# A change to a kernel

A Trainium2 kernel in raw Bass. Each change is traced through the code before it is run; then its result is given, and at the end why.

## The inputs

From the reference program:

~~~python
D_MODEL = 1024
BATCH = 1
SEQ = 256
DEPTH = 2
GRID_W = 64
CTX_LEN = 256
CHUNK = 128
ROWS_PER_CHUNK = CHUNK // GRID_W
A_GROUPS = 4
A_DIM = 128
A_WIDTH = A_GROUPS * A_DIM
B_HEADS = 4
B_DIM = 128
B_WIDTH = B_HEADS * B_DIM
MIX_WIDTH = A_WIDTH + B_WIDTH
REC_HEADS = 8
REC_DK = 128
REC_DV = 128
REC_WIDTH = REC_HEADS * REC_DV
SCAN_CHUNK = 64
D_FF = 2816
N_EXPERTS = 8
TOP_K = 2
D_EXPERT = 3584
EPS = 1e-6
F_FLOOR = 1e-30
kernel_name = 'hybrid_fourier_gmlp_hgrn2_moe_dit'
_drawn_inputs = setup_inputs
def setup_inputs(seed: int = 0) -> dict:
    key = jax.random.key(seed)
    ks = jax.random.split(key, 24)
    n_even = (DEPTH + 1) // 2
    n_odd = DEPTH // 2
    def nrm(k, shape, scale):
        return jax.random.normal(k, shape, jnp.float32) * scale
    def gain(k, shape, noise=0.02):
        return 1.0 + nrm(k, shape, noise)
    return {
        'x': nrm(ks[0], (BATCH, SEQ, D_MODEL), 1.0),
        'c': nrm(ks[1], (BATCH, D_MODEL), 1.0),
        'ctx': nrm(ks[2], (BATCH, CTX_LEN, D_MODEL), 1.0),
        'c_ctx': nrm(ks[3], (D_MODEL,), 1.0),
        'w_ada': nrm(ks[4], (DEPTH, D_MODEL, 6 * D_MODEL), 0.5 * D_MODEL ** -0.5),
        'b_ada': nrm(ks[5], (DEPTH, 6 * D_MODEL), 0.02),
        'norm_mix': gain(ks[6], (DEPTH, D_MODEL)),
        'norm_ffn': gain(ks[7], (DEPTH, D_MODEL)),
        'norm_out': gain(ks[8], (D_MODEL,)),
        'w_in_even': nrm(ks[9], (n_even, D_MODEL, A_WIDTH + 2 * B_WIDTH), D_MODEL ** -0.5),
        'gmlp_w': nrm(ks[10], (n_even, B_HEADS, CHUNK, CHUNK), 0.5 * CHUNK ** -0.5),
        'gmlp_b': gain(ks[11], (n_even, B_HEADS, CHUNK)),
        'w_out_even': nrm(ks[12], (n_even, MIX_WIDTH, D_MODEL), MIX_WIDTH ** -0.5),
        'w_in_odd': nrm(ks[13], (n_odd, D_MODEL, 5 * REC_WIDTH), D_MODEL ** -0.5),
        'rec_lb': gain(ks[14], (n_odd, 2, REC_WIDTH), 0.1),
        'rec_norm': gain(ks[15], (n_odd, REC_WIDTH)),
        'w_out_odd': nrm(ks[16], (n_odd, REC_WIDTH, D_MODEL), REC_WIDTH ** -0.5),
        'ffn_w1': nrm(ks[17], (n_even, D_MODEL, D_FF), D_MODEL ** -0.5),
        'ffn_w3': nrm(ks[18], (n_even, D_MODEL, D_FF), D_MODEL ** -0.5),
        'ffn_w2': nrm(ks[19], (n_even, D_FF, D_MODEL), D_FF ** -0.5),
        'router_w': nrm(ks[20], (n_odd, D_MODEL, N_EXPERTS), D_MODEL ** -0.5),
        'moe_w1': nrm(ks[21], (n_odd, N_EXPERTS, D_MODEL, D_EXPERT), D_MODEL ** -0.5),
        'moe_w3': nrm(ks[22], (n_odd, N_EXPERTS, D_MODEL, D_EXPERT), D_MODEL ** -0.5),
        'moe_w2': nrm(ks[23], (n_odd, N_EXPERTS, D_EXPERT, D_MODEL), D_EXPERT ** -0.5),
    }
def setup_inputs(seed=0):
    import zlib
    import numpy as np
    out = dict(_drawn_inputs(seed))
    spreads = {}
    factors = {'ctx': 8.0,
     'c_ctx': 8.0,
     'norm_mix': 6.547,
     'norm_ffn': 10.754,
     'norm_out': 9.193,
     'gmlp_b': 6.526,
     'rec_norm': 25.106}
    for name, (base, spread) in spreads.items():
        noise = np.random.default_rng([zlib.crc32(name.encode()), seed]).standard_normal(out[name].shape)
        drawn = base * np.exp(spread * noise) if base else spread * noise
        out[name] = jnp.asarray(drawn.astype(out[name].dtype))
    for name, factor in factors.items():
        out[name] = (out[name] * factor).astype(out[name].dtype)
    return out
~~~

## The kernel

This version passes the check below. Parts that the changes do not touch are left out, as marked.

~~~python
from contextlib import ExitStack
import numpy as np
import concourse.bass as bass
from concourse import mybir
F32 = mybir.dt.float32
F32R = mybir.dt.float32r
U8 = mybir.dt.uint8
U32 = mybir.dt.uint32
I32 = mybir.dt.int32
ALU = mybir.AluOpType
ACT = mybir.ActivationFunctionType
AX = mybir.AxisListType
P = 128
D = 1024
KT = D // P
N_LAT = 256
N_CTX = 256
NT = N_LAT + N_CTX
# ... lines 19 to 23 left out
HG = 2
NG = HEADS // HG
G_UNITS = 10
# ... lines 27 to 34 left out
BANK = 512
UNIT = 1024
R = 6
LEAD = 5
FF_COLS = 256
FF_IT = D_FF // FF_COLS
# ... lines 41 to 43 left out
UP_UNITS = CB * 8
EXP_UNITS = UP_UNITS + EXP_KT
U_IN_EVEN = 0
U_OUT_EVEN = U_IN_EVEN + 12
U_FFN = U_OUT_EVEN + 8
U_IN_ODD = U_FFN + FF_IT * 6
U_OUT_ODD = U_IN_ODD + 40
U_MOE = U_OUT_ODD + 8
C_ID, C_ONE, C_IOTA, C_TRI, C_SEL = 0, 128, 256, 384, 512
# ... lines 53 to 64 left out
V_C, V_CC, V_NMIX, V_NFFN, V_NOUT, V_LB, V_RNORM, V_ROWS = 0, 8, 16, 32, 48, 56, 72, 80
SH_M, SC_M, G_M, SH_F, SC_F, G_F = range(6)
# ... lines 67 to 69 left out
MASK_F = 4096
VEC_ROWS, B_ROWS = 12544, 12672
STATS = 13056
# ... lines 73 to 78 stand in the diff
G_LAT = HG * N_LAT
R_KF, R_T, R_KB, R_LF, R_LB, R_V, R_Q, R_G = (G_LAT * k for k in (0, 2, 4, 6, 8, 10, 12, 13))
R_SET = 14 * G_LAT
X_ACC, X_HID, X_SIL, X_Y, X_OUT = 0, 2048, 2560, 3072, 4096
SLOTS = 128
HALF = SLOTS // 2
X_G, X_SPR, X_YS, X_HS, X_SS = 4096, 4608, 5120, 5632, 5888
M_RING = 14
# ... lines 87 to 94 left out
FIXED = len(KINDS)
# ... lines 96 to 102 left out
W_KEY, W_SORT, W_ORD, W_CNT, W_CAP, W_SEL, W_PRE, W_PICK, W_OVER, W_TMP, W_LEFT, W_COMB = (
# ... lines 104 to 124 left out
UNITS = unit_order()
# ... lines 126 to 134 left out
def constants():
# ... lines 136 to 146 left out
    scale = 1.0 / np.sqrt(N_LAT * P)
# ... lines 148 to 159 left out
def build(nc, x, c, ctx_in, c_ctx, w_ada, b_ada, norm_mix, norm_ffn, norm_out, w_in_even, gmlp_wt, gmlp_b,
# ... lines 161 to 163 left out
    with es:
        def sb(name, shape, dt=F32):
            return es.enter_context(nc.sbuf_tensor(name, shape, dt))
        def sem(name):
            return es.enter_context(nc.semaphore(name))
# ... lines 169 to 171 left out
        xT = sb("xT", [P, KT, NT])
        h_hi = sb("h_hi", [P, KT * NT], F32R)
        h_lo = sb("h_lo", [P, KT * NT], F32R)
        s_hi = sb("s_hi", [P, 3072], F32R)
        s_lo = sb("s_lo", [P, 3072], F32R)
# ... lines 177 to 179 left out
        vT = sb("vT", [P, V_ROWS])
        bT = sb("bT", [P, 96])
        cond = sb("cond", [P, KT, 32])
        adaT = sb("adaT", [P, 2, 48, 2])
        coef = sb("coef", [P, KT, 2])
        lb = sb("lb", [P, 16])
# ... lines 186 to 191 stand in the diff
        rt_lo = sb("rt_lo", [P, KT * N_EXP], F32R)
        route = sb("route", [P, LT, 64])
        idx = sb("idx", [P, LT, 8], U32)
        rank = sb("rank", [P, LT, NO_COL + 1])
        comb = sb("comb", [P, LT, NO_COL + 1])
        trips = sb("trips", [P, T_EXPERT + NO_COL], I32)
# ... lines 198 to 207 left out
        ps = es.enter_context(nc.psum_tensor("ps", [P, 8, BANK], F32))
        ident = con[:, C_ID:C_ID + P]
        ones = con[:, C_ONE:C_ONE + P]
        iota = con[:, C_IOTA:C_IOTA + P]
        tri = con[:, C_TRI:C_TRI + P]
        def ar(at, n):
            return arena[:, at:at + n]
# ... lines 215 to 218 left out
        def hh(kt, a=0, b=NT):
            return h_hi[:, kt * NT + a:kt * NT + b]
        def hl(kt, a=0, b=NT):
            return h_lo[:, kt * NT + a:kt * NT + b]
# ... lines 223 to 227 left out
        hi_done, lo_done, pe_used = sem("hi_done"), sem("lo_done"), sem("pe_used")
# ... lines 229 to 231 left out
        cond_zero, cond_rdy, dve_seq = sem("cond_zero"), sem("cond_rdy"), sem("dve_seq")
        lb_dif, lb_exp = sem("lb_dif"), sem("lb_exp")
        ada_in = [sem(f"ada_in{k}") for k in range(A_SLOTS)]
# ... lines 235 to 240 stand in the diff
        dft_mm, dft_out, y_mm = sem("dft_mm"), sem("dft_out"), sem("y_mm")
        y32_done, yhi_done, ylo_done = sem("y32_done"), sem("yhi_done"), sem("ylo_done")
        resid = sem("resid")
        up_silu, hid_done = sem("up_silu"), sem("hid_done")
        hidhi, hidlo = sem("hidhi"), sem("hidlo")
# ... lines 246 to 317 left out
        def _(sp):
# ... lines 319 to 405 left out
            def moe_free(n):
# ... lines 407 to 411 left out
                else:
                    tau, part, v = UNITS[n - M_RING]
# ... lines 414 to 444 left out
        def _(pe):
            def three(dst, s_h, s_l, m_h, m_l, start, stop, **kw):
                pe.matmul(dst, s_h, m_h, start=start, stop=False, **kw)
                pe.matmul(dst, s_l, m_h, start=False, stop=False, **kw)
                return pe.matmul(dst, s_h, m_l, start=False, stop=stop, **kw)
            def unit(u, plus=0):
                pe.wait_ge(lo_done, plus + (u + 1))
                return w_hi[:, slot(u), :], w_lo[:, slot(u), :]
            def ada_unit(a, bank, start, stop):
                pe.wait_ge(ada_in[a % A_SLOTS], 16 * (a // A_SLOTS + 1))
                w = ada_slot(a)
                for j in range(4):
                    m = pe.matmul(ps[32 * j:32 * j + 32, bank, :], cond[:, a % KT, :], w[:, j * BANK:(j + 1) * BANK],
                                  start=start, stop=stop, skip_group_check=True)
                m.then_inc(ada_used, 1)
            def ada_pick(t, bank):
                pe.wait_ge(ada_row, t + 1)
                for q in range(4):
# ... lines 463 to 475 stand in the diff
            pe.transpose(ps[:, 0, 128:224], ar(B_ROWS, P)[0:96, :], con[0:96, C_ID:C_ID + 96]).then_inc(vec_tr, 1)
            pe.wait_ge(x_in, 16 * TT)
# ... lines 478 to 493 left out
            for blk, bank in ((0, 0), (1, 4)):
                for k in range(4):
                    hi, lo = unit(u)
# ... lines 497 to 514 left out
            for k in range(4):
                hi, lo = unit(u)
# ... lines 517 to 563 left out
            for h in range(B_H):
                for t in range(TT):
                    m = pe.matmul(ps[:, 4 + h, t * P:(t + 1) * P], ar(M_V + t * BANK + h * P, P),
                                  ar(M_GW + h * P, P), start=(t == 0), stop=False, skip_group_check=True)
                    m = pe.matmul(ps[:, 4 + h, t * P:(t + 1) * P], con[32:33, C_ONE:C_ONE + P],
                                  gb_row[:, h * P:(h + 1) * P], start=False, stop=(t == TT - 1),
# ... lines 570 to 600 stand in the diff
                    bank = 4 * (it % 2)
                    if it == 0:
                        pe.wait_ge(ada_done, 3)
                    if half == 1 and it < first + 2:
                        pe.wait_ge(resid, (12, 16)[it % 2])
                    elif it >= 2:
                        pe.wait_ge(hid_done, it - 1)
                    spare = 4 * ((it + 1) % 2)
                    for w in range(2):
                        if w == 1 and it in (2, 4, 8):
                            pe.wait_ge(ada_half, {2: 3, 4: 4, 8: 5}[it])
                        if w == 1 and it in (3, 5, 9):
                            pe.wait_ge(ada_row, {3: 4, 5: 5, 9: 6}[it])
                        if w == 1 and it in (4, 10):
                            pe.wait_ge(ada_done, {4: 4, 10: 6}[it])
                        for k in range(2):
                            hi, lo = unit(u)
                            for kk in range(4):
                                kt = 4 * k + kk
                                if it == 0 and w == 0:
                                    pe.wait_ge(h_done, KT + kt + 1)
# ... lines 622 to 625 left out
                            m.then_inc(pe_used, 1)
                            u += 1
                            if u - 1 - U_FFN in A_FFN:
# ... lines 629 to 631 left out
                                ada_unit(a, spare + 3, first_unit, w == 1 and k == 1)
                            if it in (3, 5, 9) and w == 1 and k == 0:
                                pe.wait_ge(hid_done, it)
                                ada_pick({3: 3, 5: 4, 9: 5}[it], spare + 2)
                last = first + count - 1
# ... lines 637 to 643 stand in the diff
                    for n in order:
                        if f == 0 and n == order[4]:
                            pe.wait_ge(hid_done, last + 1)
                        m = three(ps[:, n, :], hi[:, n * P:(n + 1) * P], lo[:, n * P:(n + 1) * P],
# ... lines 648 to 654 stand in the diff
                    if part == 0 and g > 0:
                        pe.wait_ge(v_rdy, g)
                    if part == 1 and g > 0:
                        pe.wait_ge(g_rdy, g)
                    if part == 2:
# ... lines 660 to 662 left out
                hi, lo = unit(U_IN_ODD + G_UNITS * g + k)
                for kk in range(4):
                    kt = 4 * half + kk
                    if g == 0 and part == 0:
                        pe.wait_ge(h_done, 2 * KT + kt + 1)
# ... lines 668 to 674 left out
                    for n in range(HG):
# ... lines 676 to 679 left out
                        else:
                            m = three(ps[:, part - 1, n * 256:(n + 1) * 256], hi[:, a:b], lo[:, a:b],
                                      hh(kt, 0, N_LAT), hl(kt, 0, N_LAT), kt == 0 and n == 0,
                                      kt == KT - 1 and n == HG - 1, skip_group_check=True)
                m.then_inc(pe_used, 1)
            def out_odd(k, blk):
                hi, lo = unit(U_OUT_ODD + 2 * k + blk)
# ... lines 687 to 700 stand in the diff
                if n == 0:
                    pe.wait_ge(b_rdy, g + 1)
                    if g > 0:
# ... lines 704 to 710 left out
                for seg in range(2):
                    for h in range(HG):
                        at = h * N_LAT + seg * P
                        dst = ps[:, 6 - n % 2, (seg * HG + h) * P:(seg * HG + h + 1) * P]
# ... lines 715 to 731 left out
            def outputs(g):
# ... lines 733 to 739 left out
                for h in range(HG):
                    dst = ps[:, 7, h * 256:(h + 1) * 256]
# ... lines 742 to 756 left out
            def diagonal(g):
# ... lines 758 to 762 left out
                for seg in range(2):
                    for h in range(HG):
                        dst = ps[:, 5, (seg * HG + h) * P:(seg * HG + h + 1) * P]
# ... lines 766 to 779 left out
            for g in range(-1, NG + 1):
                rec, end = 0 <= g < NG, g > 0
                for k in range(G_UNITS):
# ... lines 783 to 790 left out
                    if k == 3 and end:
                        pe.wait_ge(o_sq, g)
                        pe.matmul(ps[:, 7, :], ones, o_part(g - 1, 1), start=True, stop=True).then_inc(o_sum, 1)
# ... lines 794 to 801 left out
                    elif g < NG - 1:
                        project(g + 1, k)
                    elif g == NG - 1 and OUT_SLOT <= k < OUT_SLOT + 6:
# ... lines 805 to 811 stand in the diff
                for t in range(LT):
                    m = three(ps[:, 2 * t, 0:N_EXP], hh(kt, t * P, (t + 1) * P), hl(kt, t * P, (t + 1) * P),
                              rt_hi[:, kt * N_EXP:(kt + 1) * N_EXP], rt_lo[:, kt * N_EXP:(kt + 1) * N_EXP],
# ... lines 815 to 870 left out
            def scatter(kind, n, half, adds, last_s=None):
# ... lines 872 to 880 left out
                if kind == "s" and n == s_index(Q_TURN):
                    for k in range(4):
                        dst = ps[:, 6 + k // 2, k % 2 * 256:k % 2 * 256 + 256]
# ... lines 884 to 891 left out
                for k in range(4):
                    dst = ps[:, 6 + k // 2, k % 2 * 256:k % 2 * 256 + 256]
# ... lines 894 to 908 left out
            def spread_strips(q):
                for t in range(LT):
                    hot = onehot_s[:, t, q * QUART:(q + 1) * QUART].bitcast(F32)
                    for j in range(4):
                        pe.matmul(ps[j * QUART:(j + 1) * QUART, 7, t * P:(t + 1) * P], hot, ident, start=True, stop=True,
                                  skip_group_check=True)
# ... lines 915 to 920 left out
            def moe_turn(kind, tau, m, s, prev, adds, nxt):
# ... lines 922 to 929 left out
                def old_outputs(v):
                    if v in places:
                        x = places.index(v)
                        what, half = steps[x]
# ... lines 934 to 1033 left out
                for cb in range(CB):
                    if has_m:
                        pe.wait_ge(et_lo, m * CB + cb + 1)
                        for kt in range(4 * cb, 4 * cb + 4):
                            hi, lo = m_unit(UP_UNITS + kt)
# ... lines 1039 to 1084 left out
            last = adds_before(FIXED - 1) // 2
# ... lines 1086 to 1104 left out
        def _(act):
            split = [0]
            def hi(o):
# ... lines 1108 to 1110 left out
                else:
                    act.wait_ge(*moe_seen(M_ORDER[o - U_MOE]))
                    src = moe_slot(M_ORDER[o - U_MOE])
                if o >= R:
                    act.wait_ge(pe_used, o - R + 1)
                act.activation(w_hi[:, o % R, :], src, ACT.Copy).then_inc(hi_done, 1)
            def split_to(n):
                while split[0] < n:
                    hi(split[0])
                    split[0] += 1
            def ada_top(t, bank):
# ... lines 1122 to 1135 stand in the diff
                               ACT.Sqrt).then_inc(std_done, 1)
            def norm_hi(n, width):
                for kt in range(KT):
                    act.wait_ge(h32_done, KT * n + kt + 1)
                    act.activation(hh(kt, 0, width), ar(NORM_AT[n] + (3 + kt % 4) * NT, width),
                                   ACT.Copy).then_inc(hhi_done, 1)
                    if n == 0 and kt in (4, 6):
                        split_to(split[0] + 1)
            act.wait_ge(vec_out, 1)
            act.wait_ge(cond_zero, 1)
            for s in range(2):
                m = act.activation(cond[:, :, s], vT[:, V_C + s * KT:V_C + (s + 1) * KT], ACT.Silu)
            m.then_inc(cond_rdy, 1)
            act.wait_ge(lb_dif, 1)
            act.activation(lb[:, :], lb[:, :], ACT.Exp).then_inc(lb_exp, 1)
            for kt in range(KT):
# ... lines 1152 to 1158 stand in the diff
            act.activation(ar(ADA_ROW, BANK), ps[:, 1, :], ACT.Copy).then_inc(ada_row, 1)
            norm_hi(0, NT)
            split_to(U_IN_EVEN + 4 + LEAD)
            ada_top(1, 7)
            split_to(U_IN_EVEN + 8 + LEAD)
            act.wait_ge(pe_used, U_IN_EVEN + 8)
# ... lines 1165 to 1167 left out
            act.wait_ge(pe_used, U_IN_EVEN + 12)
            act.wait_ge(mask_rdy, 1)
            for n in range(4):
                act.activation(ar(M_V + n * BANK, BANK), ps[:, n, :], ACT.Gelu).then_inc(v_out, 1)
# ... lines 1172 to 1180 left out
            for g in range(4):
                act.wait_ge(y_mm, g + 1)
                act.activation(hh(g), ps[:, g, :], ACT.Copy).then_inc(yhi_done, 1)
# ... lines 1184 to 1193 stand in the diff
                act.activation(s_hi[:, f % 6 * NT:(f % 6 + 1) * NT], ar(F_HID + f * NT, NT), ACT.Copy).then_inc(hidhi, 1)
            u = U_FFN
            for first, count in FF_HALF:
                for it in range(first, first + count):
                    if it == first + count - 1:
                        act.wait_ge(hid_done, first + 2)
# ... lines 1200 to 1203 left out
                    act.wait_ge(pe_used, u)
# ... lines 1205 to 1208 left out
                    if it in (1, 3, 7):
                        ada_top({1: 3, 3: 4, 7: 5}[it], 4 * ((it + 1) % 2) + 3)
                act.wait_ge(hid_done, first + count)
# ... lines 1212 to 1223 stand in the diff
                    act.wait_ge(o_mm, p - 1)
                act.activation(by_head(base(p) + (R_LF, R_LB)[d]),
                               ps[:, 2 * d:2 * d + 2, :].rearrange("p h (s t) -> p h s t", s=2),
                               ACT.Copy).then_inc(z_out, 1)
            def gate_soft(p):
                for d in range(2):
                    act.wait_ge(z_abs, 2 * p + d + 1)
                    act.activation(gate_temp(p, d), gate_temp(p, d), ACT.Exp).then_inc(z_exp, 1)
                for d in range(2):
                    act.wait_ge(z_exp, 2 * p + d + 1)
                    act.activation(gate_temp(p, d), gate_temp(p, d), ACT.Ln, bias=1.0).then_inc(soft_rdy, 1)
# ... lines 1235 to 1259 left out
            for g in range(-1, NG + 1):
                p, rec, end, proj = g + 1, 0 <= g < NG, g > 0, g < NG - 1
                for k in range(G_UNITS):
# ... lines 1263 to 1294 left out
                    if k == 6 and proj:
                        act.wait_ge(pe_used, U_IN_ODD + G_UNITS * p + 6)
                        act.activation(ar(base(p) + R_V, TT * HG * P), ps[:, 0:2, :], ACT.Copy).then_inc(v_rdy, 1)
                        gate_soft(p)
                        if p == 0:
                            act.activation(lnlb[:, :], lb1[:, :], ACT.Ln).then_inc(lnlb_in, 1)
                    if k == 8 and proj:
                        act.wait_ge(lnlb_rdy, 1)
# ... lines 1303 to 1314 stand in the diff
            for part in (s_hi, s_lo):
                for t in range(LT):
                    for kq in range(2):
                        act.wait_ge(tk_mm, n + 1)
                        act.activation(part[:, t * D + kq * BANK:t * D + (kq + 1) * BANK], ps[:, 4 + n % 4, :],
                                       ACT.Copy).then_inc(tk_out, 1)
                        n += 1
            def gather_hi(m):
                act.wait_ge(ga_mm, tally(m, 1, 1))
                act.activation(s_hi[:, 2048:3072], ps[:, 0:2, :], ACT.Copy).then_inc(ga_hi, 1)
            def gathered_s(s, bank):
                act.wait_ge(sx_ga, tally(s, 1, 1))
                act.activation(ar(X_G, KT * HALF), ps[:, bank, :], ACT.Copy).then_inc(sx_g, 1)
# ... lines 1328 to 1334 left out
            def turned_s(s, cb, bank, quart):
                act.wait_ge(sx_mm, tally(s, CB, cb + 1))
                dst = hidden_s[:, cb * 4 * HALF:(cb + 1) * 4 * HALF]
                if quart:
                    dst = dst.rearrange("p (j q c) -> p q j c", j=4, q=2)
                    out_of = ps[:, bank, 0:256].rearrange("p (q j c) -> p q j c", q=2, j=4)
                else:
                    dst = dst.rearrange("p (j q c) -> p q j c", j=2, q=2)
                    out_of = ps[:, bank, 0:256].rearrange("p (q j c) -> p q j c", q=2, j=2)
                act.activation(dst, out_of, ACT.Copy).then_inc(sx_t, 1)
            def moe_turn(kind, tau, m, s, prev, nxt):
                has_m, has_s, both, quart = kind != "S", kind != "M", kind in ("Q", "P"), kind == "Q"
                prev_kind, prev_m, prev_s = prev
                for v in range(EXP_UNITS):
# ... lines 1349 to 1352 left out
                    if v % 8 == 0 and 8 <= v <= UP_UNITS:
                        cb = v // 8 - 1
                        if has_m:
                            act.wait_ge(pe_used, U_MOE + m * EXP_UNITS + v)
                            bank = cb % 2 if both else 2 * (cb % 2)
# ... lines 1358 to 1404 left out
        def _(dve):
# ... lines 1406 to 1411 left out
            def lo(o):
# ... lines 1413 to 1416 left out
            def split_to(n):
                while split[0] < n:
                    lo(split[0])
                    split[0] += 1
            def ada_sum(t, bank):
                dve.wait_ge(ada_used, KT * (t + 1))
                dve.wait_ge(ada_half, t)
                dve.tensor_tensor(ar(ADA_ROW, BANK), ar(ADA_ROW, BANK), ps[:, bank, :], ALU.add).then_inc(ada_row, 1)
            def ada_cols(t, bank):
                layer, third = t // 3, t % 3
                dve.wait_ge(ada_sel, t + 1)
                dst = adaT[:, layer, 16 * third:16 * (third + 1), :].rearrange("p (j q) s -> p j q s", j=4)
                add = bias[:, layer, 16 * third:16 * (third + 1), :].rearrange("p (j q) s -> p j q s", j=4)
                src = ps[:, bank, 0:32].rearrange("p (q j s) -> p j q s", q=4, j=4)
                for s in range(2):
                    m = dve.tensor_tensor(dst[:, :, :, s], src[:, :, :, s], add[:, :, :, s], ALU.add)
                m.then_inc(ada_done, 1)
            def norm_var(n, width):
                inv = ar(NORM_AT[n] + 2 * NT, width)
                dve.wait_ge(sq_mm, KT * (n + 1))
                dve.tensor_scalar(inv, ps[:, 3, 0:width], 1.0 / D, EPS, ALU.mult, ALU.add).then_inc(var_done, 1)
                dve.wait_ge(std_done, n + 1)
                link(dve.reciprocal(inv, inv))
            def norm_dve(n, width, layer, gain, sh, sc, streams):
                base = NORM_AT[n]
                inv = ar(base + 2 * NT, width)
                for s in range(2):
                    m = dve.scalar_tensor_tensor(coef[:, :, s], adaT[:, layer, sc * KT:(sc + 1) * KT, s], 1.0,
                                                 vT[:, gain + layer * KT:gain + (layer + 1) * KT], ALU.add, ALU.mult)
                link(m)
                def lo_h(kt):
                    dve.wait_ge(hhi_done, KT * n + kt + 1)
                    dve.tensor_tensor(hl(kt, 0, width), ar(base + (3 + kt % 4) * NT, width),
                                      hh(kt, 0, width).bitcast(F32), ALU.subtract).then_inc(h_done, 1)
                for kt in range(KT):
                    if kt >= 2:
                        lo_h(kt - 2)
                    if kt >= 4:
                        dve.wait_ge(h_done, KT * n + kt - 3)
                    t = ar(base + (3 + kt % 4) * NT, width)
                    link(dve.tensor_tensor(t, xT[:, kt, 0:width], inv, ALU.mult))
                    for s in range(streams):
                        a, b = s * N_LAT, (s + 1) * N_LAT
                        m = dve.tensor_scalar(t[:, a:b], t[:, a:b], coef[:, kt, s:s + 1],
                                              adaT[:, layer, sh * KT + kt, s:s + 1], ALU.mult, ALU.add)
                    m.then_inc(h32_done, 1)
                    if n == 0 and kt in (6, 7):
# ... lines 1464 to 1469 stand in the diff
                    m = dve.scalar_tensor_tensor(xT[:, kt, a:b], src[:, a:b],
                                                 adaT[:, layer, gate * KT + kt, s:s + 1], xT[:, kt, a:b],
                                                 ALU.mult, ALU.add)
                m.then_inc(resid, 1)
            dve.wait_ge(con_in, 16)
            dve.memset(eps[:, :], EPS)
# ... lines 1476 to 1480 left out
            bias = bT[:, :].rearrange("p (l v) -> p l v", l=2).unsqueeze(3).broadcast_to([P, 2, 48, 2])
            lbv = vT[:, V_LB:V_LB + 16]
            dve.tensor_tensor(lb[:, :], lbv, lbv, ALU.subtract).then_inc(lb_dif, 1)
# ... lines 1484 to 1511 left out
            dve.tensor_scalar(rs[:, :], mv[:, :, 1], EPS, None, ALU.add).then_inc(lnv, 1)
            dve.wait_ge(lns, 1)
            link(dve.reciprocal(rs[:, :], rs[:, :]))
            for k in range(16):
                vt = ar(M_V + k * P, P)
                dve.tensor_scalar(vt, vt, mv[:, k, 0:1], rs[:, k:k + 1], ALU.subtract, ALU.mult).then_inc(ln_done, 1)
            for g in range(4):
                dve.wait_ge(yhi_done, g + 1)
                dve.tensor_tensor(hl(g), ps[:, g, :], hh(g).bitcast(F32), ALU.subtract).then_inc(ylo_done, 1)
            for h in range(4):
                dve.wait_ge(y_mm, 4 + h + 1)
                if h >= 2:
                    dve.wait_ge(ylo_done, 4 + h - 1)
                dve.tensor_tensor(ar(M_TMP + h % 2 * NT, NT), ps[:, 4 + h, :], ar(M_U + h * NT, NT),
                                  ALU.mult).then_inc(y32_done, 1)
# ... lines 1527 to 1546 stand in the diff
                dve.tensor_tensor(s_lo[:, sl], ar(F_HID + f * NT, NT), s_hi[:, sl].bitcast(F32),
                                  ALU.subtract).then_inc(hidlo, 1)
            u = U_FFN
            for half, (first, count) in enumerate(FF_HALF):
                for it in range(first, first + count):
# ... lines 1552 to 1563 left out
                                      ALU.mult).then_inc(hid_done, 1)
                    if it in (2, 4, 8):
                        ada_sum({2: 3, 4: 4, 8: 5}[it], 4 * ((it + 1) % 2) + 3)
# ... lines 1567 to 1581 stand in the diff
                    dve.wait_ge(rlo_done, (p - 1) * HG)
                z = ar(base(p) + (R_LF, R_LB)[d], 2 * G_LAT)
                dve.scalar_tensor_tensor(gate_temp(p, d), z, -1.0, z, ALU.mult, ALU.min).then_inc(z_abs, 1)
            def gate_logs(p, d):
# ... lines 1586 to 1589 left out
                dve.scalar_tensor_tensor(kfl, lfl, 0.0, gate_temp(p, d), ALU.max, ALU.add).then_inc(soft_out, 1)
                dve.wait_ge(soft_out, 2 * p + d + 1)
                dve.scalar_tensor_tensor(lfl, lfl, 0.0, gate_temp(p, d), ALU.min, ALU.subtract).then_inc(s_log, 1)
# ... lines 1593 to 1651 left out
            for g in range(-1, NG + 1):
                p, rec, end, proj = g + 1, 0 <= g < NG, g > 0, g < NG - 1
                for k in range(G_UNITS):
# ... lines 1655 to 1673 left out
                    if k == 5 and end:
                        for h in range(HG):
                            n = (g - 1) * HG + h
                            dve.wait_ge(rhi_done, n + 1)
                            dve.tensor_tensor(s_lo[:, n * N_LAT:(n + 1) * N_LAT], lat(base(g - 1) + R_T)[:, h, :],
                                              s_hi[:, n * N_LAT:(n + 1) * N_LAT].bitcast(F32),
                                              ALU.subtract).then_inc(rlo_done, 1)
# ... lines 1681 to 1688 left out
                            dve.tensor_scalar(lnlb[:, :], lnlb[:, :], LN_NONE, None, ALU.max).then_inc(lnlb_rdy, 1)
                    if k == 9 and proj:
                        for d in range(2):
# ... lines 1692 to 1706 stand in the diff
            link(m)
            for t in range(LT):
                m = dve.max(route[:, t, 8:16], route[:, t, 0:8])
# ... lines 1710 to 1714 left out
            dve.tensor_tensor(route[:, :, 50:51], route[:, :, 9:10], route[:, :, 8:9], ALU.subtract).then_inc(rt_dif, 1)
# ... lines 1716 to 1721 left out
            dve.tensor_tensor(route[:, :, 32:40], route[:, :, 18:26], route[:, :, 40:48], ALU.add).then_inc(pick, 1)
# ... lines 1723 to 1745 left out
            def route_sort():
# ... lines 1747 to 1751 left out
                order = ar(W_ORD, LEVELS2)
# ... lines 1753 to 1818 left out
            def one_hots_s(col, first):
                for t in range(LT):
                    dst = onehot_s[:, t, :].rearrange("p (j c) -> p j c", j=2)
# ... lines 1822 to 1973 left out
def kernel(**inputs):
# ... lines 1975 to 1978 left out
    for name in _INS:
# ... lines 1980 to 1984 left out
        args.append(nc.dram_tensor(f"in_{name}", a.shape, mybir.dt.from_np(a.dtype), kind="ExternalInput").ap())
    for name, a in zip(("cst", "msk"), constants()):
        arrays[name] = a
        args.append(nc.dram_tensor(name, a.shape, mybir.dt.from_np(a.dtype), kind="ExternalInput").ap())
    args.append(nc.dram_tensor("out", (1, N_LAT, D), F32, kind="ExternalOutput").ap())
    build(nc, *args)
    return _run(nc, [arrays], core_ids=[0]).results[0]["out"]
~~~

## The check

Each version is built for the chip and then run in the instruction-level simulator with its race detector on. The run must end, and the outputs must be finite and agree with the reference within bounds. A version can fail by a data race, a semaphore race, a deadlock, NaN or inf, wrong values, a read of memory that it has not written, or a refusal by the build. The simulator fills memory that was never written with NaN and refuses most reads of bytes that still belong to an earlier tile.

## Change 1, to the kernel above

~~~diff
--- before.py
+++ after.py
@@ -73,6 +73,9 @@
 GB_ROW = 13312
 ADA_ROW = 13824
 A_SLOT_AT = [(4096, 9728), (6144, 8192), (6144, 8192), (8192, 10240), (8192, 10240), (8192, 10240)]
+NORM_ORDER = [range(KT), (0, 1, 2, 3, 5, 6, 7, 4), (4, 5, 6, 7, 0, 1, 2, 3), range(KT)]
+NORM_BANK = [3, 3, 4, 4, 3]
+NORM_XC = [None, 0, 0, 4096]
 RESID_AT = [0, 0, 16, 24, 32]
 NORM_AT = [6144, 8192, 8192, 8192, 8192]
 F_HID, F_SIL = 0, 6144
@@ -186,6 +189,7 @@
         lb1 = sb("lb1", [P, 16])
         lnlb = sb("lnlb", [P, 16])
         eps = sb("eps", [P, 1])
+        junk = sb("junk", [P, 1])
         scratch = sb("scratch", [P, A_COLS])
         rt32 = sb("rt32", [P, KT * N_EXP])
         rt_hi = sb("rt_hi", [P, KT * N_EXP], F32R)
@@ -235,6 +239,7 @@
         ada_used, ada_half = sem("ada_used"), sem("ada_half")
         ada_row, ada_sel, ada_done = sem("ada_row"), sem("ada_sel"), sem("ada_done")
         sq_done, sq_mm, var_done, std_done = sem("sq_done"), sem("sq_mm"), sem("var_done"), sem("std_done")
+        coef_rdy, bank_done = sem("coef_rdy"), sem("bank_done")
         h32_done, hhi_done, h_done = sem("h32_done"), sem("hhi_done"), sem("h_done")
         a_out, u_out, v_out = sem("a_out"), sem("u_out"), sem("v_out")
         lnv, lns, ln_done = sem("lnv"), sem("lns"), sem("ln_done")
@@ -463,13 +468,11 @@
                     m = pe.matmul(ps[:, bank, 8 * q:8 * q + 8], ar(ADA_ROW + q * P, P), con[:, C_SEL:C_SEL + 8],
                                   start=True, stop=True)
                 m.then_inc(ada_sel, 1)
-            def norm_sum(n, width):
-                if 0 < n < 4:
-                    pe.wait_ge(resid, RESID_AT[n] + (4 if n < 3 else KT))
-                for kt in range(KT):
-                    pe.wait_ge(sq_done, KT * n + kt + 1)
-                    pe.matmul(ps[:, 3, 0:width], ones, ar(NORM_AT[n] + kt % 2 * NT, width),
-                              start=(kt == 0), stop=(kt == KT - 1)).then_inc(sq_mm, 1)
+            def norm_sum(n, width, first=0, last=KT):
+                for i in range(first, last):
+                    pe.wait_ge(sq_done, KT * n + i + 1)
+                    pe.matmul(ps[:, NORM_BANK[n], 0:width], ones, ar(NORM_AT[n] + i % 2 * NT, width),
+                              start=(i == 0), stop=(i == KT - 1)).then_inc(sq_mm, 1)
             pe.wait_ge(con_in, 16)
             pe.wait_ge(vec_in, 16 * 8)
             pe.transpose(ps[:, 0, 0:V_ROWS], ar(VEC_ROWS, P)[0:V_ROWS, :], con[0:V_ROWS, C_ID:C_ID + V_ROWS])
@@ -570,31 +573,48 @@
                                   skip_group_check=True)
                 m.then_inc(y_mm, 1)
             u = U_OUT_EVEN
-            for blk in range(2):
-                bank = 4 * blk
-                for k in range(4):
-                    hi, lo = unit(u)
+            def out_even(n, kk, k, blk, hi, lo):
+                a, b, kt = kk * BANK + n * P, kk * BANK + (n + 1) * P, 2 * k + kk
+                return three(ps[:, 4 * blk + n, :], hi[:, a:b], lo[:, a:b], hh(kt), hl(kt), kt == 0, kt == KT - 1)
+            for k in range(4):
+                hi, lo = unit(u)
+                for kk in range(2):
+                    pe.wait_ge(ylo_done, 2 * k + kk + 1 if k >= 2 else 4)
+                    for n in range(4):
+                        m = out_even(n, kk, k, 0, hi, lo)
+                m.then_inc(pe_used, 1)
+                u += 1
+                if k == 0:
+                    pe.wait_ge(y32_done, 1)
+                ada_unit(2 * KT + 4 + k, 4, k == 0, k == 3)
+            pe.wait_ge(ylo_done, 8)
+            for k in range(2):
+                hi, lo = unit(u)
+                for kk in range(2):
+                    for n in (1, 2, 3, 0):
+                        if k == 0 and kk == 0 and n == 0:
+                            pe.wait_ge(ada_row, 3)
+                        m = out_even(n, kk, k, 1, hi, lo)
+                m.then_inc(pe_used, 1)
+                u += 1
+                if k == 1:
+                    pe.wait_ge(resid, 1)
+                    ada_pick(2, 0)
+            ends = [unit(u), unit(u + 1)]
+            for n in (1, 2, 3, 0):
+                for k in (2, 3):
                     for kk in range(2):
-                        kt = 2 * k + kk
-                        if blk == 0:
-                            pe.wait_ge(ylo_done, kt + 1 if kt >= 4 else 4)
-                        else:
-                            pe.wait_ge(ylo_done, 8)
-                        for n in ((0, 1, 2, 3), (1, 2, 3, 0))[blk]:
-                            if blk == 1 and kt == 0 and n == 0:
-                                pe.wait_ge(ada_row, 3)
-                            a, b = kk * BANK + n * P, kk * BANK + (n + 1) * P
-                            m = three(ps[:, bank + n, :], hi[:, a:b], lo[:, a:b], hh(kt), hl(kt), kt == 0, kt == KT - 1)
-                    m.then_inc(pe_used, 1)
-                    u += 1
-                    if blk == 0:
-                        if k == 0:
-                            pe.wait_ge(y32_done, 1)
-                        ada_unit(2 * KT + 4 + k, 4, k == 0, k == 3)
-                    elif k == 1:
-                        pe.wait_ge(resid, 1)
-                        ada_pick(2, 0)
-            norm_sum(1, NT)
+                        m = out_even(n, kk, k, 1, *ends[k - 2])
+                    if n == 0:
+                        m.then_inc(pe_used, 1)
+                if n != 0:
+                    m.then_inc(bank_done, 1)
+                if n == 1:
+                    pe.wait_ge(resid, 4)
+                    norm_sum(1, NT, 0, 4)
+                if n == 3:
+                    norm_sum(1, NT, 4, 5)
+            norm_sum(1, NT, 5)
             u = U_FFN
             for half, (first, count) in enumerate(FF_HALF):
                 for it in range(first, first + count):
@@ -637,7 +657,8 @@
                 order = [(n + 4 * ((last + 1) % 2)) % KT for n in range(KT)]
                 pe.wait_ge(hid_done, last)
                 pe.wait_ge(ada_done, (5, 6)[half])
-                for f in range(2 * count):
+                by_bank = 3 if half == 1 else 0
+                for f in range(2 * count - by_bank):
                     pe.wait_ge(hidlo, 2 * first + f + 1)
                     hi, lo = unit(u)
                     sl = f % 6 * NT
@@ -648,7 +669,22 @@
                                   s_hi[:, sl:sl + NT], s_lo[:, sl:sl + NT], f == 0, f == 2 * count - 1)
                     m.then_inc(pe_used, 1)
                     u += 1
-            norm_sum(2, NT)
+            ends = []
+            for f in range(2 * count - by_bank, 2 * count):
+                pe.wait_ge(hidlo, 2 * first + f + 1)
+                ends.append((f, f % 6 * NT) + unit(u))
+                u += 1
+            for i, n in enumerate(order):
+                for f, sl, hi, lo in ends:
+                    m = three(ps[:, n, :], hi[:, n * P:(n + 1) * P], lo[:, n * P:(n + 1) * P],
+                              s_hi[:, sl:sl + NT], s_lo[:, sl:sl + NT], False, f == 2 * count - 1)
+                    if i == KT - 1:
+                        m.then_inc(pe_used, 1)
+                if i < KT - 1:
+                    m.then_inc(bank_done, 1)
+                if i >= 2:
+                    norm_sum(2, NT, i - 2, i - 1)
+            norm_sum(2, NT, KT - 2)
             def project(g, k):
                 part, half = k // 2, k % 2
                 if half == 0:
@@ -687,14 +723,23 @@
                 pe.wait_ge(rlo_done, 2 * k + 2)
                 if k == 0 and blk == 0:
                     pe.wait_ge(g_rdy, NG)
+                def part(kk, n):
+                    kt, a, b = 2 * k + kk, kk * BANK + n * P, kk * BANK + (n + 1) * P
+                    dst = ps[:, 2 * blk + n // 2, n % 2 * 256:n % 2 * 256 + 256]
+                    return three(dst, hi[:, a:b], lo[:, a:b], s_hi[:, kt * N_LAT:(kt + 1) * N_LAT],
+                                 s_lo[:, kt * N_LAT:(kt + 1) * N_LAT], kt == 0 and n % 2 == 0,
+                                 kt == KT - 1 and n % 2 == 1, skip_group_check=True)
+                if k == 3:
+                    for n in range(4):
+                        for kk in range(2):
+                            m = part(kk, n)
+                        m.then_inc(bank_done if n < 3 else pe_used, 1)
+                        if 4 * blk + n >= 2:
+                            norm_sum(3, N_LAT, 4 * blk + n - 2, 4 * blk + n - 1)
+                    return
                 for kk in range(2):
-                    kt = 2 * k + kk
                     for n in range(4):
-                        a, b = kk * BANK + n * P, kk * BANK + (n + 1) * P
-                        dst = ps[:, 2 * blk + n // 2, n % 2 * 256:n % 2 * 256 + 256]
-                        m = three(dst, hi[:, a:b], lo[:, a:b], s_hi[:, kt * N_LAT:(kt + 1) * N_LAT],
-                                  s_lo[:, kt * N_LAT:(kt + 1) * N_LAT], kt == 0 and n % 2 == 0,
-                                  kt == KT - 1 and n % 2 == 1, skip_group_check=True)
+                        m = part(kk, n)
                 m.then_inc(pe_used, 1)
             def level(g, n):
                 b, hs = base(g), LEVELS[n]
@@ -805,7 +850,7 @@
                         out_odd((k - OUT_SLOT) // 2, k % 2)
             out_odd(3, 0)
             out_odd(3, 1)
-            norm_sum(3, N_LAT)
+            norm_sum(3, N_LAT, KT - 2)
             pe.wait_ge(rt_rdy, 1)
             for kt in range(KT):
                 pe.wait_ge(h_done, 3 * KT + kt + 1)
@@ -1122,14 +1167,30 @@
                 act.wait_ge(ada_used, KT * t + 4)
                 act.wait_ge(ada_sel, t)
                 act.activation(ar(ADA_ROW, BANK), ps[:, bank, :], ACT.Copy).then_inc(ada_half, 1)
-            def squares(n, width):
+            def square(n, i, width):
+                if i >= 2:
+                    act.wait_ge(sq_mm, KT * n + i - 1)
+                act.activation(ar(NORM_AT[n] + i % 2 * NT, width), xT[:, NORM_ORDER[n][i], 0:width],
+                               ACT.Square).then_inc(sq_done, 1)
+            def norm(n, width, layer, sh, streams):
+                act.wait_ge(coef_rdy, n)
+                for i, kt in enumerate(NORM_ORDER[n]):
+                    act.wait_ge(resid, RESID_AT[n] + i + 1)
+                    square(n, i, width)
+                    for s in range(streams):
+                        act.activation(ar(NORM_XC[n] + kt * width + s * N_LAT, N_LAT), xT[:, kt, s * N_LAT:(s + 1) * N_LAT],
+                                       ACT.Identity, scale=coef[:, kt, s:s + 1])
+                inv = ar(NORM_AT[n] + 2 * NT, width)
+                act.wait_ge(sq_mm, KT * (n + 1))
+                act.activation(inv, ps[:, NORM_BANK[n], 0:width], ACT.Ln, bias=eps[:, 0:1], scale=1.0 / D).then_inc(var_done, 1)
+                act.wait_ge(var_done, n + 1)
+                act.activation(inv, inv, ACT.Exp, scale=-0.5).then_inc(std_done, 1)
                 for kt in range(KT):
-                    if n > 0:
-                        act.wait_ge(resid, RESID_AT[n] + kt + 1)
-                    if n > 0 or kt >= 2:
-                        act.wait_ge(sq_mm, KT * n + kt - 1)
-                    act.activation(ar(NORM_AT[n] + kt % 2 * NT, width), xT[:, kt, 0:width],
-                                   ACT.Square).then_inc(sq_done, 1)
+                    act.wait_ge(h32_done, KT * n + kt + 1)
+                    for s in range(streams):
+                        m = act.activation(hh(kt, s * N_LAT, (s + 1) * N_LAT), ar(NORM_XC[n] + kt * width + s * N_LAT, N_LAT),
+                                           ACT.Identity, bias=adaT[:, layer, sh * KT + kt, s:s + 1])
+                    m.then_inc(hhi_done, 1)
             def norm_std(n, width):
                 act.wait_ge(var_done, n + 1)
                 act.activation(ar(NORM_AT[n] + 2 * NT, width), ar(NORM_AT[n] + 2 * NT, width),
@@ -1152,7 +1213,8 @@
                 act.wait_ge(x_tr, kt + 1)
                 act.activation(xT[:, kt, :], ps[:, (1 + kt) % 8, :], ACT.Copy).then_inc(x_out, 1)
             act.wait_ge(x_out, 8)
-            squares(0, NT)
+            for i in range(KT):
+                square(0, i, NT)
             norm_std(0, NT)
             split_to(2)
             act.wait_ge(ada_used, KT)
@@ -1184,10 +1246,10 @@
             for h in range(4):
                 act.wait_ge(y32_done, h + 1)
                 act.activation(hh(4 + h), ar(M_TMP + h % 2 * NT, NT), ACT.Copy).then_inc(yhi_done, 1)
-            split_to(U_OUT_EVEN + 8 + LEAD)
-            squares(1, NT)
-            norm_std(1, NT)
-            norm_hi(1, NT)
+            split_to(U_FFN + LEAD - 1)
+            act.activation(junk[:, :], eps[:, :], ACT.Ln)
+            norm(1, NT, 0, SH_F, 2)
+            split_to(U_FFN + LEAD)
             def hidden_hi(f, slot_free=0):
                 if slot_free:
                     act.wait_ge(pe_used, slot_free)
@@ -1212,12 +1274,11 @@
                 for f in range(2 * count):
                     if f >= 4:
                         hidden_hi(f, u + f - 6 + 1 if f >= 6 else 0)
-                    split_to(u + f + LEAD)
+                    split_to(min(u + f + LEAD, U_IN_ODD + LEAD - 2))
                 u += 2 * count
+            act.activation(junk[:, :], eps[:, :], ACT.Ln)
+            norm(2, NT, 1, SH_M, 2)
             split_to(U_IN_ODD + LEAD)
-            squares(2, NT)
-            norm_std(2, NT)
-            norm_hi(2, NT)
             def gate_out(p, d):
                 act.wait_ge(pe_used, U_IN_ODD + G_UNITS * p + 2 * d + 2)
                 if p >= 2:
@@ -1303,12 +1364,10 @@
                         for d in range(2):
                             gate_exp(p, d)
                     split_to(units_before(g, k) + 1 + LEAD)
-            split_to(U_OUT_ODD + 8 + LEAD)
-            squares(3, N_LAT)
-            norm_std(3, N_LAT)
-            norm_hi(3, N_LAT)
             act.wait_ge(rt_in, 16)
             act.activation(rt_hi[:, :], rt32[:, :], ACT.Copy).then_inc(rt_hid, 1)
+            split_to(U_OUT_ODD + 8 + LEAD)
+            norm(3, N_LAT, 1, SH_F, 1)
             act.wait_ge(rt_dif, 1)
             act.activation(route[:, :, 50:51], route[:, :, 50:51], ACT.Exp).then_inc(rt_exp, 1)
             n = 0
@@ -1464,6 +1523,28 @@
                         split_to(split[0] + 1)
                 lo_h(KT - 2)
                 lo_h(KT - 1)
+            def norm_coef(layer, gain, sc):
+                for s in range(2):
+                    m = dve.scalar_tensor_tensor(coef[:, :, s], adaT[:, layer, sc * KT:(sc + 1) * KT, s], 1.0,
+                                                 vT[:, gain + layer * KT:gain + (layer + 1) * KT], ALU.add, ALU.mult)
+                m.then_inc(coef_rdy, 1)
+            def norm(n, width, layer, sh, streams):
+                inv = ar(NORM_AT[n] + 2 * NT, width)
+                def low(kt):
+                    dve.wait_ge(hhi_done, KT * n + kt + 1)
+                    for s in range(streams):
+                        a, b = s * N_LAT, (s + 1) * N_LAT
+                        m = dve.scalar_tensor_tensor(hl(kt, a, b), ar(NORM_XC[n] + kt * width + a, N_LAT),
+                                                     adaT[:, layer, sh * KT + kt, s:s + 1], hh(kt, a, b).bitcast(F32),
+                                                     ALU.add, ALU.subtract)
+                    m.then_inc(h_done, 1)
+                dve.wait_ge(std_done, n + 1)
+                for kt in range(KT):
+                    xc = ar(NORM_XC[n] + kt * width, width)
+                    dve.tensor_tensor(xc, xc, inv, ALU.mult).then_inc(h32_done, 1)
+                    if kt:
+                        low(kt - 1)
+                low(KT - 1)
             def add_resid(kt, src, layer, gate, streams):
                 for s in range(streams):
                     a, b = s * N_LAT, (s + 1) * N_LAT
@@ -1527,20 +1608,22 @@
                 dve.wait_ge(yhi_done, 4 + h + 1)
                 dve.tensor_tensor(hl(4 + h), ar(M_TMP + h % 2 * NT, NT), hh(4 + h).bitcast(F32),
                                   ALU.subtract).then_inc(ylo_done, 1)
-            for blk in range(2):
-                split_to(U_OUT_EVEN + 4 * blk + 4 + LEAD)
-                dve.wait_ge(pe_used, U_OUT_EVEN + 4 * (blk + 1))
-                if blk == 0:
-                    ada_sum(2, 4)
-                    dve.wait_ge(ada_done, 2)
-                for n in range(4):
-                    add_resid(4 * blk + n, ps[:, 4 * blk + n, :], 0, G_M, 2)
-                if blk == 0:
-                    split_to(U_OUT_EVEN + 6 + LEAD)
-                    ada_cols(2, 0)
-            norm_var(1, NT)
+            split_to(U_OUT_EVEN + 4 + LEAD)
+            dve.wait_ge(pe_used, U_OUT_EVEN + 4)
+            ada_sum(2, 4)
+            dve.wait_ge(ada_done, 2)
+            for n in range(4):
+                add_resid(n, ps[:, n, :], 0, G_M, 2)
+            split_to(U_OUT_EVEN + 6 + LEAD)
+            ada_cols(2, 0)
             dve.wait_ge(ada_done, 3)
-            norm_dve(1, NT, 0, V_NFFN, SH_F, SC_F, 2)
+            norm_coef(0, V_NFFN, SC_F)
+            split_to(U_FFN + LEAD - 1)
+            for i, n in enumerate((1, 2, 3, 0)):
+                dve.wait_ge(*((bank_done, i + 1) if i < 3 else (pe_used, U_FFN)))
+                add_resid(4 + n, ps[:, 4 + n, :], 0, G_M, 2)
+            norm(1, NT, 0, SH_F, 2)
+            split_to(U_FFN + LEAD)
             def hidden_lo(f, tile):
                 dve.wait_ge(hidhi, tile + 1)
                 sl = slice(f % 6 * NT, (f % 6 + 1) * NT)
@@ -1567,15 +1650,20 @@
                 for f in range(2 * count):
                     if f >= 4:
                         hidden_lo(f, 2 * first + f)
-                    split_to(u + f + LEAD)
+                    split_to(min(u + f + LEAD, U_IN_ODD + LEAD - 2))
                 u += 2 * count
-                split_to(u + LEAD)
-                dve.wait_ge(pe_used, u)
-                for n in range(KT):
-                    add_resid(n, ps[:, n, :], 0, G_F, 2)
-            norm_var(2, NT)
+                if half == 0:
+                    split_to(u + LEAD)
+                    dve.wait_ge(pe_used, u)
+                    for n in range(KT):
+                        add_resid(n, ps[:, n, :], 0, G_F, 2)
             dve.wait_ge(ada_done, 6)
-            norm_dve(2, NT, 1, V_NMIX, SH_M, SC_M, 2)
+            norm_coef(1, V_NMIX, SC_M)
+            for i, n in enumerate(NORM_ORDER[2]):
+                dve.wait_ge(*((bank_done, 3 + i + 1) if i < KT - 1 else (pe_used, U_IN_ODD)))
+                add_resid(n, ps[:, n, :], 0, G_F, 2)
+            norm(2, NT, 1, SH_M, 2)
+            split_to(U_IN_ODD + LEAD)
             def gate_abs(p, d):
                 dve.wait_ge(z_out, 2 * p + d + 1)
                 if d == 0 and p >= 2:
@@ -1692,15 +1780,14 @@
                             gate_floor(p, d)
                             context(p, d)
                     split_to(units_before(g, k) + 1 + LEAD)
-            split_to(U_OUT_ODD + 8 + LEAD)
-            for blk in range(2):
-                dve.wait_ge(pe_used, U_OUT_ODD + 7 + blk)
-                for n in range(4):
-                    add_resid(4 * blk + n, ps[:, 2 * blk + n // 2, n % 2 * 256:n % 2 * 256 + 256], 1, G_M, 1)
-            norm_var(3, N_LAT)
-            norm_dve(3, N_LAT, 1, V_NFFN, SH_F, SC_F, 1)
             dve.wait_ge(rt_hid, 1)
             dve.tensor_tensor(rt_lo[:, :], rt32[:, :], rt_hi[:, :].bitcast(F32), ALU.subtract).then_inc(rt_rdy, 1)
+            split_to(U_OUT_ODD + 8 + LEAD)
+            norm_coef(1, V_NFFN, SC_F)
+            for n in range(KT):
+                dve.wait_ge(*((bank_done, 10 + n // 4 * 3 + n % 4 + 1) if n % 4 < 3 else (pe_used, U_OUT_ODD + 7 + n // 4)))
+                add_resid(n, ps[:, n // 2, n % 2 * 256:n % 2 * 256 + 256], 1, G_M, 1)
+            norm(3, N_LAT, 1, SH_F, 1)
             dve.wait_ge(lg_mm, 1)
             for t in range(LT):
                 m = dve.tensor_copy(route[:, t, 0:8], ps[:, 2 * t, 0:N_EXP])
~~~

### Trace

1. Hunks in order.
- Constants: adds `NORM_ORDER`, `NORM_BANK = [3, 3, 4, 4, 3]`, `NORM_XC = [None, 0, 0, 4096]`.
- Buffers and semaphores: adds `junk` [P,1], `coef_rdy`, `bank_done`.
- PE `norm_sum`: takes a range, drops the `resid` wait, uses `NORM_BANK`.
- PE even output: the last two units go bank by bank (4 to 7), mixed with `norm_sum(1)` in bank 3.
- PE FFN half 1: the last three units go bank by bank, mixed with `norm_sum(2)` in bank 4.
- PE `out_odd`: k == 3 goes per output block, mixed with `norm_sum(3)` in bank 4.
- ACT: `square` and `norm` replace `squares`; the `split_to` bounds move; the `rt_hid` copy moves up.
- DVE: `norm_coef` and `norm`; residual adds per bank on `bank_done`; `rt_lo` moves up.

2. Counts of `resid`. Norm 1 waits `RESID_AT[1] + i + 1` = 1..8. DVE adds tiles 0..3, then 5, 6, 7, 4, as `NORM_ORDER[1]` reads them. Norm 2 waits 17..24. With `FF_IT` = 2816/256 = 11, the last `it` is 10, so `order` is (n+4)%8 = 4,5,6,7,0,1,2,3, equal to `NORM_ORDER[2]`. Norm 3 waits 25..32. All agree.

3. Counts of `bank_done`. Norm 1 gives 3 and norm 2 gives 7, in all 10. Norm 3 gives 11..13 for blk 0 and 14..16 for blk 1. DVE waits for `i + 1`, `3 + i + 1` and `10 + n // 4 * 3 + n % 4 + 1`. They agree.

4. Arena. For norm 1, `XC` is 0..4095, with squares and `inv` at 8192..9727. ACT writes `XC` after `resid` 1, which DVE raises after its last y-tile subtraction. `F_HID` at 0 is written later only from matmuls that needed every `h_done`. For norm 2, `XC` covers old `F_HID` tiles; their readers `hidden_hi` and `hidden_lo` precede the ACT writes: `hidden_lo` waits for `hidhi`, and DVE runs it before it raises `resid` 17, for which ACT waits. Closed. What else has used 4096..6143 by norm 3, or is loaded there, is in lines left out.

5. ACT to DVE handover of `XC`. The `ACT.Identity` writes carry no increment, but a later ACT instruction raises `std_done`, on which DVE waits. The Trainium skill's PSUM page says that the ScalarE queue is strict FIFO, and ACT passes waits on `sq_mm` and `var_done` in between. `inv` is written by Ln, waited for through `var_done`, then by Exp. Each `hl` read of `XC` follows `hhi_done`, which follows `h32_done`. Closed.

6. Could the mixed PE stream wait on an ACT that itself waits on PE? ACT's line is `act.wait_ge(pe_used, o - R + 1)` with R = 6, and `split_to(n)` runs o up to n-1.

7. Norm 1: `split_to(U_FFN + LEAD - 1)` ends at o = U_FFN+3, which waits for `pe_used` >= U_FFN-2. Before the bank-by-bank part PE has counted 4 + 2 units, that is U_OUT_EVEN+6 = U_FFN-2. The wait is met before PE blocks in `norm_sum(1, NT, 0, 4)`. `ends` needs units U_FFN-2 and U_FFN-1, which this split covers. DVE uses the same bound. `coef_rdy` 1 needs `ada_cols(2, 0)`, whose `ada_pick` precedes the blocking point. Closed, with no unit to spare.

8. Norm 2: the clamp `U_IN_ODD + LEAD - 2` = U_IN_ODD+3 ends at o = U_IN_ODD+2 and waits for `pe_used` >= U_IN_ODD-3. PE leaves `by_bank = 3` units uncounted, so it has U_IN_ODD-3 at that point. The wait is met exactly. At i = 2 PE waits for `sq_done` 17, which needs `resid` 17 from `bank_done` 4, raised at i = 0. Bank 4 has been read by then, because the square follows that residual add. Closed.

9. Norm 3: ACT has `split_to(U_OUT_ODD + 8 + LEAD)` and then `norm(3, N_LAT, 1, SH_F, 1)`. U_MOE = U_OUT_ODD+8, so the last o is U_MOE+4. Its wait is `pe_used` >= U_MOE+4-6+1 = U_MOE-1 = U_OUT_ODD+7.

10. PE at that place: the six units of k = 0..2 have been counted, so `pe_used` is U_OUT_ODD+6. `out_odd(3, 0)` runs n = 0 (`bank_done` 11), n = 1 (12), n = 2 (13). At n = 2, `4 * blk + n >= 2` holds, and `norm_sum(3, N_LAT, 0, 1)` executes `pe.wait_ge(sq_done, 25)`. The increment to U_OUT_ODD+7 comes only from `m.then_inc(bank_done if n < 3 else pe_used, 1)` at n = 3, behind that wait in the same PE stream.

11. Who raises `sq_done` to 25? Norms 0, 1 and 2 give 24. The 25th is `square(3, 0, ...)` inside `norm(3, ...)`, which stands after the `split_to` in ACT's stream. ACT is held at o = U_MOE+4 for U_OUT_ODD+7; PE is held for `sq_done` 25. Could an earlier `split_to` have passed that unit already? It would need the same `pe_used` value, since the wait belongs to the unit and not to the call. Could another engine raise `pe_used`? In the printed code each such increment sits on a PE matmul, and the unit waits rely on it counting units in order. The cycle stands on every schedule.

12. DVE: `split_to(U_OUT_ODD + 8 + LEAD)` also stands before `norm_coef` and the residual adds. The body of `lo` is left out, but it forms the low part from `w_hi` of the same unit, so it must follow `hi_done` of U_MOE+4. Even if DVE went on, ACT would still not reach the square.

13. The version before had `squares(3)` behind the same split, but its PE stream counted both k = 3 units before any `norm_sum(3)`, so U_OUT_ODD+7 was reached. The bounds for norms 1 and 2 were reduced by 1 and 2; this one was not.

14. Remaining place: in `out_odd`, n = 0 and n = 1 share bank `2 * blk + n // 2`. DVE may read columns 0..255 after `bank_done` 11 while PE writes columns 256..511 of that bank. The skill's PSUM page counts a TensorE write and a VectorE read on one bank and quadrant as a collision even at disjoint columns. By step 12, however, DVE does not reach this read before the cycle closes.

15. The moved `rt_hid` and `rt_lo` use their own buffers and wait on `rt_in` and `rt_hid`. Where the `rt32` load is issued is left out; the verdict does not need it.

16. Ranking: the ACT/PE cycle at norm 3 is certain and is met first; the bank sharing of step 14 lies behind it. The forecast is a hang, with PE waiting for `sq_done` 25 and ACT for `pe_used` U_OUT_ODD+7.

Verdict before the run: it deadlocks (chance of passing: 3 in 100).

### Result

The version deadlocked.

~~~text
DeadlockException: Deadlock detected!
simulate(): machine quiescent with 38 timeline(s) still parked — deadlock:
  core 0 I-16096: parked on SemWait { wait: SyncWait { sync_type: semaphore, id: 116, ant_name: Some("pe_used"), wait_mode: sem_ge_imm, wait_value: Some(133), wait_reg: None }, receive_overhead_ns: 8 }
  core 0 I-18394: parked on SemWait { wait: SyncWait { sync_type: semaphore, id: 114, ant_name: Some("hi_done"), wait_mode: sem_ge_imm, wait_value: Some(139), wait_reg: None }, receive_overhead_ns: 7 }
[cut]
~~~

## Trying a fix

Steps 9 to 12 found the cycle: `pe_used` 133 is U_OUT_ODD+7 and `hi_done` 139 is unit U_MOE+4, for DVE. The engines and further parked timelines are cut. A bound lower by one supplies the order. Step 14's bank sharing, next behind it, is closed too.

~~~diff
--- before.py
+++ after.py
@@ -1367,6 +1367,7 @@
             act.wait_ge(rt_in, 16)
             act.activation(rt_hi[:, :], rt32[:, :], ACT.Copy).then_inc(rt_hid, 1)
+            split_to(U_OUT_ODD + 8 + LEAD - 1)
+            norm(3, N_LAT, 1, SH_F, 1)
             split_to(U_OUT_ODD + 8 + LEAD)
-            norm(3, N_LAT, 1, SH_F, 1)
             act.wait_ge(rt_dif, 1)
             act.activation(route[:, :, 50:51], route[:, :, 50:51], ACT.Exp).then_inc(rt_exp, 1)
@@ -1783,10 +1784,11 @@
             dve.wait_ge(rt_hid, 1)
             dve.tensor_tensor(rt_lo[:, :], rt32[:, :], rt_hi[:, :].bitcast(F32), ALU.subtract).then_inc(rt_rdy, 1)
-            split_to(U_OUT_ODD + 8 + LEAD)
+            split_to(U_OUT_ODD + 8 + LEAD - 1)
             norm_coef(1, V_NFFN, SC_F)
             for n in range(KT):
-                dve.wait_ge(*((bank_done, 10 + n // 4 * 3 + n % 4 + 1) if n % 4 < 3 else (pe_used, U_OUT_ODD + 7 + n // 4)))
+                dve.wait_ge(*((bank_done, 12 + n // 4 * 3) if n % 4 < 2 else (pe_used, U_OUT_ODD + 7 + n // 4)))
                 add_resid(n, ps[:, n // 2, n % 2 * 256:n % 2 * 256 + 256], 1, G_M, 1)
             norm(3, N_LAT, 1, SH_F, 1)
+            split_to(U_OUT_ODD + 8 + LEAD)
             dve.wait_ge(lg_mm, 1)
             for t in range(LT):
~~~

The last early split now needs `pe_used` 132, which the six earlier units supply; unit U_MOE+4 follows the norm. DVE waits for whole banks, and each count it needs is raised before PE waits for the matching square. The remaining risk is the left-out use of arena columns 4096 to 6143 and the left-out expert loads, either of which may show a race now that norm 3 runs. Chance of passing: 74 in 100.

The patched version passed the check.

The run confirms that the lowered bound opens the cycle; it does not test the bank hunk alone, nor a chip, on which the patched version was not run. The patch cures the fault. It gives up splitting U_MOE+4 before norm 3, and the even tiles' residual adds wait for both halves of their bank. Regrouping PE's k = 3 block would be another place to mend. "for DVE" rested on the left-out body of `lo`. PE's wait for `sq_done` 25 is not among the printed message lines; it is read from the code.

## Why change 1 failed

Rule, from the code: an increment behind a wait in one stream cannot release that wait. In the original kernel the same split was safe because PE counted both k = 3 units before any `norm_sum(3)`. A chip would hang too: the Trainium skill's page on debugging hangs names unsatisfiable semaphore waits as a cause.

The trace in hindsight. The forecast of a hang was right. Steps 9 to 11 decided it and hold. Step 12, which rested on the left-out body of `lo`, agrees with the message's wait for `hi_done` 139, although the message does not name the engine. Steps 2 and 8 took the last `it` as 10 with `FF_HALF` left out; step 4 relied on the left-out lines that write `F_HID`, while the `h_done` wait it used is printed.

Step 14's second fault, DVE reading half of a bank while PE writes the other half, was not reached in the first run. The patched version does not have it: DVE takes both tiles of a bank only after `bank_done` 12 or 15, or after the unit's `pe_used`, when both halves are written.

To carry over. When a consumer step is moved ahead of the increment that frees a ring slot, recompute every prefetch bound placed before the work it waits for; here two of three such bounds were lowered and the third was left one unit too high.
